# A change to a kernel

A Trainium2 kernel in raw Bass. Each change is traced through the code before it is run; then its result is given, and at the end why.

## The inputs

From the reference program:

~~~python
D_MODEL = 2048
BATCH = 1
SEQ = 256
DEPTH = 2
HEAD_DIM = 128
N_HEADS = D_MODEL // HEAD_DIM
D_MIX = N_HEADS * HEAD_DIM
FOX_HEADS = N_HEADS // 2
NSA_HEADS = N_HEADS - FOX_HEADS
NSA_KV_HEADS = 2
NSA_GROUP = NSA_HEADS // NSA_KV_HEADS
CMP_BLOCK = 32
CMP_STRIDE = 16
SEL_BLOCK = 64
SEL_TOPK = 16
WINDOW = 512
Q_BLOCK = 128
SEL_Q_CHUNK = 16
D_FF = 5632
CONV_WIDTH = 3
ROPE_THETA = 10000.0
FORGET_BIAS_INIT = 3.0
FORCE_BONUS = 1000.0
NEG_INF = -1e30
TINY = 1e-30
EPS = 1e-6
D_IN = 3 * FOX_HEADS * HEAD_DIM + FOX_HEADS + NSA_HEADS * HEAD_DIM + 6 * NSA_KV_HEADS * HEAD_DIM + 3 * NSA_HEADS
kernel_name = "hymba_fox_nsa_convffn_adaln"
_drawn_inputs = setup_inputs
def setup_inputs(seed: int = 0) -> dict:
    key = jax.random.key(seed)
    ks = jax.random.split(key, 20)
    f32 = jnp.float32
    nrm = lambda k, shape, sc: jax.random.normal(k, shape, f32) * sc
    L, D, HD = DEPTH, D_MODEL, HEAD_DIM
    return {
        "x": nrm(ks[0], (BATCH, SEQ, D), 1.0),
        "c": nrm(ks[1], (BATCH, D), 1.0),
        "attn_norm_g": 1.0 + nrm(ks[2], (L, D), 0.01),
        "ffn_norm_g": 1.0 + nrm(ks[3], (L, D), 0.01),
        "w_ada": nrm(ks[4], (L, D, 6 * D), 0.5 * D ** -0.5),
        "b_ada": nrm(ks[5], (L, 6 * D), 0.01),
        "w_in": nrm(ks[6], (L, D, D_IN), D ** -0.5),
        "b_fgate": FORGET_BIAS_INIT + nrm(ks[7], (L, FOX_HEADS), 0.5),
        "cmp_pos_k": nrm(ks[8], (L, CMP_BLOCK, HD), 0.02),
        "cmp_pos_v": nrm(ks[9], (L, CMP_BLOCK, HD), 0.02),
        "w_cmp1_k": nrm(ks[10], (L, CMP_BLOCK * HD, HD), (CMP_BLOCK * HD) ** -0.5),
        "w_cmp2_k": nrm(ks[11], (L, HD, HD), HD ** -0.5),
        "w_cmp1_v": nrm(ks[12], (L, CMP_BLOCK * HD, HD), (CMP_BLOCK * HD) ** -0.5),
        "w_cmp2_v": nrm(ks[13], (L, HD, HD), HD ** -0.5),
        "w_out": nrm(ks[14], (L, D_MIX, D), D_MIX ** -0.5),
        "w_up": nrm(ks[15], (L, D, 2 * D_FF), D ** -0.5),
        "conv_w": nrm(ks[16], (L, CONV_WIDTH, 2 * D_FF), CONV_WIDTH ** -0.5),
        "conv_b": nrm(ks[17], (L, 2 * D_FF), 0.01),
        "w_down": nrm(ks[18], (L, D_FF, D), D_FF ** -0.5),
        "final_norm_g": 1.0 + nrm(ks[19], (D,), 0.01),
    }
def setup_inputs(seed=0):
    import zlib
    import numpy as np
    out = dict(_drawn_inputs(seed))
    spreads = {}
    factors = {'attn_norm_g': 8.0,
     'ffn_norm_g': 8.0,
     'b_ada': 3.967,
     'cmp_pos_k': 8.0,
     'cmp_pos_v': 30.48,
     'conv_b': 8.0,
     'final_norm_g': 34.213}
    for name, (base, spread) in spreads.items():
        noise = np.random.default_rng([zlib.crc32(name.encode()), seed]).standard_normal(out[name].shape)
        drawn = base * np.exp(spread * noise) if base else spread * noise
        out[name] = __import__('jax').numpy.asarray(drawn.astype(out[name].dtype))
    for name, factor in factors.items():
        out[name] = (out[name] * factor).astype(out[name].dtype)
    return out
~~~

## The kernel

This version passes the check below. Parts that the changes do not touch are left out, as marked.

~~~python
from contextlib import ExitStack
import numpy as np
import concourse.bass as bass
from concourse import mybir
ALU = mybir.AluOpType
ACT = mybir.ActivationFunctionType
AX = mybir.AxisListType
F32 = mybir.dt.float32
F32R = mybir.dt.float32r
P = 128
D = 2048
T = 256
TB = T // P
KT = D // P
DEPTH = 2
HD = 128
FOX = 8
NSA = 8
KV = 2
# ... lines 20 to 26 left out
NC = (T - CB) // CS + 1
# ... lines 28 to 33 left out
ZNQ = 3 * FOX
ZKC, ZVC, ZKS, ZVS, ZKW, ZVW = (ZNQ + NSA + KV * n for n in range(6))
ZT = ZNQ + NSA + 6 * KV
SLOTS = 4
ASLOTS = 4
HSLOTS = 2
BANKS = 4
# ... lines 41 to 53 left out
M_SHA, M_SCA, M_GA, M_SHF, M_SCF, M_GF = (KT * n for n in range(6))
# ... lines 55 to 87 left out
    def __init__(self, name, layer, iters, items, groups=0, ktiles=(), first_group=0, after=None, first_chunk=0):
        self.name, self.layer, self.iters, self.items = name, layer, iters, items
        self.groups, self.ktiles, self.first_group = groups, ktiles, first_group
        self.first_chunk = first_chunk
        self.after, self.hands_on = after, False
        if after:
            after.hands_on = True
        self.m_per = sum(x[0] == "M" for x in items)
# ... lines 96 to 99 left out
def weave(groups, steps, adas=()):
# ... lines 101 to 107 left out
def plan():
    four = (4, 4, 4, 4)
    down = (4,) * 8 + (3,) * 4
# ... lines 111 to 114 left out
    def add(name, layer, iters, items, **k):
# ... lines 116 to 120 left out
    for l in range(DEPTH):
        if l == 0:
            add("pre", l, 4, [("P", c, r) for c in range(2) for r in range(KT // 4)])
        nsaa = add("nsaa", l, 3, weave(1, 4, () if l else one), groups=1, ktiles=four)
# ... lines 125 to 129 left out
        nsab = add("nsab", l, 1, items, groups=2, ktiles=four, first_group=3, after=nsaa)
        foxa = add("foxa", l, 1, weave(2, 4, half), groups=2, ktiles=four, after=nsab)
        add("foxb", l, 4, weave(1, 4, heads), groups=1, ktiles=four, first_group=2, after=foxa)
        add("outn", l, 2, weave(2, 2), groups=2, ktiles=(4, 4))
        add("outf", l, 2, weave(2, 2, () if l else (3, 5, 3, 5)), groups=2, ktiles=(4, 4))
        up = add("up", l, 11, weave(2, 4, () if l else (1, 2, 2, 3, 1, 2, 2, 3)), groups=2, ktiles=four)
# ... lines 136 to 142 left out
        x.s0, x.m0, x.a0, x.b0, x.g0, x.r0 = s, m, a, b, g, r
# ... lines 144 to 159 left out
class Chain:
    def __init__(self, eng, sem):
        self.eng, self.sem, self.base, self.k, self.i, self.per = eng, sem, 0, 0, None, 0
    def __call__(self, ins):
# ... lines 164 to 166 left out
        self.eng.wait_ge(self.sem, at)
# ... lines 168 to 178 left out
def trunk(nc, xT, par, pos, consts, w_ada, w_in, w_cmp1_k, w_cmp1_v, w_cmp2_k, w_cmp2_v,
# ... lines 180 to 190 left out
    with ExitStack() as ctx:
# ... lines 192 to 200 left out
        x_sb = place("x_sb", [P, KT, T])
        hb = place("hb", [P, KT, 2 * T], F32R)
        whi = place("whi", [P, HSLOTS, 4, 512], F32R)
        ring = at[0]
        raw = place("raw", [P, SLOTS, 4, 512])
        wlo = place("wlo", [P, SLOTS, 4, 512], F32R, offset=ring)
        par_sb = place("par_sb", [P, V_N])
        mod = place("mod", [P, DEPTH * 6 * KT])
# ... lines 209 to 215 left out
        ub = place("ub", [P, 4, T + 2])
# ... lines 217 to 219 left out
        evb = place("evb", [P, BANKS, T], offset=scratch)
# ... lines 221 to 232 left out
        nrm = place("nrm", [P, KT, T], offset=arena)
# ... lines 234 to 239 left out
        wx = inside("wx", [P, KT, 32])
        wxlo = place("wxlo", [P, KT, 32], F32R, offset=wx_at)
        wxhi = inside("wxhi", [P, KT, 32], F32R)
# ... lines 243 to 275 left out
        ps = ctx.enter_context(nc.psum_tensor("ps", [P, 8, 512], F32))
        sem = {}
        def S(name):
            if name not in sem:
                sem[name] = ctx.enter_context(nc.semaphore(name))
            return sem[name]
        full = [S(f"slot_full{n}") for n in range(SLOTS)]
        ada_full = [S(f"ada_full{n}") for n in range(ASLOTS)]
        acol_ready, sq_added = S("acol_ready"), S("sq_added")
        x_loaded, par_loaded, ext_loaded = S("x_loaded"), S("par_loaded"), S("ext_loaded")
        stored = S("stored")
# ... lines 287 to 293 stand in the diff
        sq_ready, ss_ready, ssb_ready, var_ready, root_ready, t_ready, hh_ready, h_ready = (
            S(n) for n in ("sq_ready", "ss_ready", "ssb_ready", "var_ready", "root_ready", "t_ready",
                           "hh_ready", "h_ready"))
        hhi_ready = S("hhi_ready")
        x_done, cact_ready, ones_ready = S("x_done"), S("cact_ready"), S("ones_ready")
        dve_own, act_own, pool_own = S("dve_own"), S("act_own"), S("pool_own")
        xsq_ready, xhi_ready, xlo_ready, ext_sum, lg_ready, eg_ready, lf_ready, cum_ready, bias_ready = (
            S(n) for n in ("xsq_ready", "xhi_ready", "xlo_ready", "ext_sum", "lg_ready", "eg_ready", "lf_ready",
                           "cum_ready", "bias_ready"))
        xb_ready, gel_ready, cmp_ready, cmpc_ready, vsw_t, vsw_ready = (
            S(n) for n in ("xb_ready", "gel_ready", "cmp_ready", "cmpc_ready",
                           "vsw_t", "vsw_ready"))
        zero_ready, rope_ready, stage_ready, r_ready, s_ready, nb_ready, p_ready, pn_ready = (
            S(n) for n in ("zero_ready", "rope_ready", "stage_ready", "r_ready", "s_ready",
                           "nb_ready", "p_ready", "pn_ready"))
        pt_ready, ptc_ready, pv_ready, ohi_ready, o_done = (
            S(n) for n in ("pt_ready", "ptc_ready", "pv_ready", "ohi_ready", "o_done"))
        def modc(l, tile):
            return mod[:, l * 6 * KT + tile:l * 6 * KT + tile + 1]
        def flat(tile):
            return tile.rearrange("p o t -> p (o t)")
        def rows(w, k0, kn):
            return w[k0 * P:(k0 + kn) * P, :].rearrange("(k p) n -> p k n", p=P)
        def tiles_out(x, i=None):
            n = x.iters if i is None else i
            return n * (4 * x.groups) + (BANKS + 4 * x.g0)
# ... lines 320 to 323 left out
        def _(sp):
            def slot_wait(s, i, x):
                if s < SLOTS:
                    return
                who, counts = {"M": (w_used, nm), "W": (w1_used, nw), "P": (pre_used, na)}[kinds[s - SLOTS]]
# ... lines 329 to 334 left out
            def source(x, i, item):
# ... lines 336 to 340 left out
                if kind == "P":
                    return rows(w_ada, 4 * q, 4)[:, :, bass.ds(i * 1024 + g * 512, 512)]
                k0, kn = sum(x.ktiles[:q]), x.ktiles[q]
                if x.name in ("foxa", "foxb"):
                    return rows(w_in[l], k0, kn)[:, :, bass.ds(i * (512 * x.groups) + (x.first_group + g) * 512, 512)]
                if x.name in ("nsaa", "nsab"):
                    return rows(w_in[l], k0, kn)[:, :, bass.ds(i * 512 + ((x.first_group + g) * 512 + FF0 + FOX), 512)]
                if x.name in ("outn", "outf"):
# ... lines 349 to 353 left out
            def stream(x, i):
                for posn, item in enumerate(y for y in x.items if y[0] != "A"):
                    s = x.s0 + (i if isinstance(i, int) else 1) * x.r_per + posn
                    slot_wait(s, i, x)
                    slot = s % SLOTS
                    src = source(x, i, item)
                    if isinstance(src, list):
                        parts = [(raw[:, slot, :, v * 256:(v + 1) * 256], src[v]) for v in range(2)]
                    else:
                        n_rows = src.shape[1]
                        dst = raw[:, slot].rearrange("p k (j n) -> p (k j) n", n=P) if item[0] == "W" else raw[:, slot]
                        cut = (n_rows + 1) // 2
                        parts = [(dst[:, 0:cut], src[:, 0:cut]), (dst[:, cut:n_rows], src[:, cut:n_rows])]
                    for d_, s_ in parts:
                        sp.dma_start(d_, s_).then_inc(full[slot], 16)
            sp.dma_start(par_sb[:], par).then_inc(par_loaded, 16)
            for x in phases:
                stream(x, 0)
                if x.name == "pre":
                    sp.dma_start(x_sb[:], xT).then_inc(x_loaded, 16)
                if x.name == "nsaa":
# ... lines 375 to 381 left out
                    sp.dma_start(wx[:, :, 0:FOX], rows(w_in[l], 0, KT)[:, :, FF0:FF0 + FOX]).then_inc(ext_loaded, 16)
                    sp.dma_start(wx[:, :, FOX:32], rows(w_in[l], 0, KT)[:, :, NG0:D_IN]).then_inc(ext_loaded, 16)
# ... lines 384 to 391 left out
        def arrived(eng, x, i, posn):
            per, n = x.r_per // SLOTS, ring_pos(x, posn)
            eng.wait_ge(full[n % SLOTS], i * (32 * per) + 32 * (x.s0 // SLOTS + n // SLOTS + 1))
        def k_end(x, q):
            return sum(x.ktiles[:q + 1])
        def early_steps(x):
            if x.name not in ("nsaa", "outn", "outf", "up"):
                return []
            return [n for n, y in enumerate(x.items) if y[0] == "M"][:HSLOTS]
        def following(x):
            name, l = {"foxb": ("outn", x.layer), "outn": ("outf", x.layer), "outf": ("up", x.layer),
                       "down": ("nsaa", x.layer + 1)}.get(x.name, (None, 0))
            return phase(name, l) if name and l < DEPTH else None
        def ada_place(x, c):
            return (6, acc2) if x.name == "pre" and c == 1 else (7, acc)
        def m_pos(x, posn):
            return sum(y[0] == "M" for y in x.items[:posn])
        def m_index(x, i, posn):
# ... lines 410 to 415 stand in the diff
            pe.wait_ge(cact_ready, 1)
            def main_step(x, i, posn):
                _, g, q = x.items[posn]
                m = m_index(x, i, posn)
                slot, high = ring_pos(x, posn) % SLOTS, m_pos(x, posn) % HSLOTS
                pe.wait_ge(lo_ready, m + 1)
                if x.name == "outn":
                    pe.wait_ge(o_done, n_of(x.layer, NSA - 1 + q))
                elif x.name == "outf":
                    pe.wait_ge(o_done, n_of(x.layer, NSA + k_end(x, q)))
                if x.name in ("nsaa", "up"):
                    pe.wait_ge(h_ready, 4 * (2 * x.layer + (x.name == "up")) + q + 1)
                if x.name == "down":
                    pe.wait_ge(act_ready, 1 + FT // 2 * x.layer + (sum(x.ktiles[:q + 1]) + 1) // 2)
                first, last = q == 0, q == len(x.ktiles) - 1
                k0, kn = sum(x.ktiles[:q]), x.ktiles[q]
                rhs = {"down": actb, "outn": ob}.get(x.name, hb)
                for b in range(BANKS):
                    if first:
# ... lines 435 to 443 stand in the diff
                mm.then_inc(w_used, 1)
            def ada_total(x, i, posn, start=True):
                pe.wait_ge(ada_used, a_index(x, i, posn))
                if x.name == "foxa" and m_pos(x, posn) > 3:
                    pe.wait_ge(vsw_ready, x.layer + 1)
                elif x.name == "foxb" and not (isinstance(i, int) and i == 0):
                    pe.wait_ge(o_done, i * 2 + n_of(x.layer, 0))
                bank, sums = ada_place(x, x.items[posn - 1][1])
                for b in range(4):
                    mm = pe.matmul(ps[:, bank, b:b + 1], sums[:, b * P:(b + 1) * P], ones[:, 0:1],
                                   start=start, stop=start)
                if not start:
                    mm = pe.matmul(ps[:, bank, 0:4], ones[:], zeros[:], start=False, stop=True)
                mm.then_inc(ada_sum, 1)
            def ada_half(x, i, posn):
# ... lines 459 to 465 left out
                for b in range(4):
                    if b == 3:
                        pe.wait_ge(ada_used, a_index(x, i, posn + 1))
                    mm = pe.matmul(ps[:, bank, b:b + 1], raw[:, ring_pos(x, posn) % SLOTS, 3, b * P:(b + 1) * P],
                                   cact[:, 4 * r + 3:4 * r + 4], start=False, stop=False)
                mm.then_inc(pre_used, 1)
            def chunk_ends(x, posn):
                for n in range(posn + 1, len(x.items)):
                    if x.items[n][0] == "M":
                        return None
                    if x.items[n][0] == "A" and x.items[n][2] == KT - 1:
                        return n + 1
                return None
            def run(x, after_step=None):
                def body(i):
                    for posn, item in enumerate(x.items):
# ... lines 482 to 488 left out
                        elif item[0] == "P":
                            ada_half(x, i, posn)
                            if item[2] == KT // 4 - 1:
# ... lines 492 to 502 left out
            def norm(n):
                if n:
                    pe.wait_ge(sq_added, BANKS + KT * n)
# ... lines 506 to 510 left out
            def prelude(l, step):
                if step == 0:
                    pe.wait_ge(xlo_ready, l + 1)
                    for k in range(KT):
                        pe.matmul(ps[0:32, 5, :], wxhi[:, k, :], hb[:, k, :], start=k == 0, stop=False)
                        mm = pe.matmul(ps[0:32, 5, T:2 * T], wxlo[:, k, :], hb[:, k, 0:T], start=False, stop=k == KT - 1)
                    mm.then_inc(ext_sum, 1)
                elif step == 2:
                    pe.wait_ge(esum_ready, l + 1)
                    for tb in range(TB):
                        mm = pe.transpose(ps[:, 5, tb * 32:tb * 32 + 32], esum[0:32, tb * P:(tb + 1) * P],
                                          c_sb[0:32, C_ID:C_ID + 32])
                    mm.then_inc(ext_t, 1)
                if step in HIDDEN:
# ... lines 525 to 532 left out
                    for j in range(16):
                        w = raw[:, ring_pos(x, posn) % SLOTS].rearrange("p k (j n) -> p (k j) n", n=P)[:, j, :]
                        mm = pe.matmul(ps[:, 4, 0:KV * NC], w, xb[:, kind, half * 16 + j, :],
                                       start=half == 0 and j == 0, stop=half == 1 and j == 15)
                    mm.then_inc(w1_used, 1)
                if step == 6:
                    pe.wait_ge(lf_ready, l + 1)
                    for tb in range(TB):
                        mm = pe.matmul(ps[0:FOX, 5, P:P + T], lf[:, tb, :],
                                       c_sb[:, C_TRI + tb * T:C_TRI + (tb + 1) * T],
                                       start=tb == 0, stop=tb == TB - 1)
                    mm.then_inc(cum_ready, 1)
                if step == 9:
                    compressed(l, 1)
                if step == 10:
                    pe.wait_ge(bank_free, tiles_out(phase("nsab", l)))
                    pe.wait_ge(cmpc_ready, 2 * l + 2)
                    pe.wait_ge(mod_ready, phase("foxa", l).first_chunk + phase("foxa", l).chunks - 1)
                    for n, tile in enumerate((ZVS, ZVW)):
                        for g in range(KV):
                            for tb in range(TB):
                                dst = ps[:, 6 + n, (g * TB + tb) * P:(g * TB + tb + 1) * P]
                                mm = pe.transpose(dst, z[:, tile + g, tb * P:(tb + 1) * P], ident)
                    mm.then_inc(vsw_t, 1)
            def compressed(l, kind):
                pe.wait_ge(gel_ready, 2 * l + kind + 1)
                if kind == 0:
                    mm = pe.matmul(ps[:, 6, 0:KV * NC], w2[:, 0, :], gel[:], start=True, stop=True)
                else:
                    pe.wait_ge(cmpc_ready, 2 * l + 1)
                    for g in range(KV):
                        mm = pe.matmul(ps[0:NC, 6, g * P:(g + 1) * P], gel[:, g * NC:(g + 1) * NC],
                                       w2[:, 1, :], start=True, stop=True)
                mm.then_inc(cmp_ready, 1)
            def scores(bank, q, keys, n, left=None, right=None):
                for m, (tb, kb) in enumerate(((0, 0), (1, 0), (1, 1))):
                    dst = ps[:, bank, m * P:(m + 1) * P]
                    diag = tb == kb
                    mm = pe.matmul(dst, q[:, tb * P:(tb + 1) * P], keys[:, kb * P:(kb + 1) * P],
                                   start=True, stop=not (left is not None or diag))
                    if left is not None:
                        mm = pe.matmul(dst, left[0:40, tb * P:(tb + 1) * P], right[0:40, kb * P:(kb + 1) * P],
                                       start=False, stop=not diag)
                    if diag:
                        mm = pe.matmul(dst, ident, neg, start=False, stop=True)
# ... lines 578 to 592 left out
            def turn_cs(l, i, j):
# ... lines 594 to 599 left out
                for m in range(2):
                    mm = pe.transpose(ps[:, 4, (m + 2) * P:(m + 3) * P], pr[:, j, 0, m * P:(m + 1) * P], ident)
                mm.then_inc(pt_ready, 1)
            def turn_sw(l, i, j):
                pe.wait_ge(ptc_ready, (i * 2 + j) * 2 + (24 * l + 1))
                pe.transpose(ps[:, 4, 0:P], pr[:, j, 0, 2 * P:3 * P], ident)
                for m in range(3):
                    mm = pe.transpose(ps[:, 4, (m + 1) * P:(m + 2) * P], pr[:, j, 1, m * P:(m + 1) * P], ident)
                mm.then_inc(pt_ready, 1)
            def nsa_values(l, i, j):
# ... lines 610 to 617 left out
                for u in range(2):
                    v, t = vsw[:, u, j], pt[:, u]
                    pe.matmul(ps[:, 7, P:T], v[:, 1, :], t[:, T:3 * P], start=False, stop=False)
                    mm = pe.matmul(ps[:, 7, 0:T], v[:, 0, :], t[:, 0:T], start=False, stop=u == 1)
                mm.then_inc(pv_ready, 1)
# ... lines 623 to 643 left out
            def fox_turn(l, h):
# ... lines 645 to 647 left out
                for m in range(3):
                    mm = pe.transpose(ps[:, 4, (m + 1) * P:(m + 2) * P], pr[:, h % 2, 0, m * P:(m + 1) * P], ident)
                mm.then_inc(pt_ready, 1)
# ... lines 651 to 661 left out
            for l in range(DEPTH):
# ... lines 663 to 666 left out
                run(phase("nsaa", l))
                run(phase("nsab", l), lambda i, step: prelude(l, step))
                run(phase("foxa", l), lambda i, step: prelude(l, 8 + step))
                run(phase("foxb", l), lambda i, step: nsa_heads(l, i, step))
# ... lines 671 to 677 left out
                run(phase("outn", l), lambda i, step: fox_heads(l, 4 * i + step + LEAD))
                run(phase("outf", l), lambda i, step: fox_heads(l, FOX + LEAD) if i == 0 and step == 0 else None)
                norm(2 * l + 1)
                run(phase("up", l))
                run(phase("down", l))
            norm(2 * DEPTH)
        @block.scalar
        def _(act):
            own = Chain(act, act_own)
            act.wait_ge(par_loaded, 16)
            act.activation(cact[:], par_sb[:, V_C:V_C + KT], ACT.Silu).then_inc(cact_ready, 1)
            def split_hi(x, i, posn):
                slot, m = ring_pos(x, posn) % SLOTS, m_pos(x, posn)
                kn = x.ktiles[x.items[posn][2]]
                arrived(act, x, i, posn)
                if not (isinstance(i, int) and i == 0 and x.m0 + m < HSLOTS):
                    act.wait_ge(w_used, i * x.m_per + (x.m0 + m - HSLOTS + 1))
                act.activation(whi[:, m % HSLOTS, 0:kn, :], raw[:, slot, 0:kn, :], ACT.Copy)\
                   .then_inc(hi_ready, 1)
# ... lines 697 to 719 stand in the diff
            def conv_col(l, tile, n):
                return par_sb[:, bass.ds(tile * 3 + (l * V_L + V_CW + n), 1)]
            def out_conv(x, i, g, stage):
                l = x.layer
                G = i * x.groups + g
# ... lines 725 to 733 stand in the diff
                        if b == 0:
                            act.wait_ge(act_ready, G + (n0 + 1))
                        act.wait_ge(bank_free, i * (4 * x.groups) + (BANKS + 4 * (x.g0 + g) + b + 1))
                        act.activation(yb[:, b, :], ub[:, b, 2:T + 2], ACT.Identity,
                                       bias=par_sb[:, bass.ds(tile + (l * V_L + V_CB), 1)],
                                       scale=conv_col(l, tile, 2)).then_inc(conv_y, 1)
                elif stage == 2:
                    act.wait_ge(conv_done, G * 1 + (n0 + 2))
                    act.activation(yb[:, 0:2, :], yb[:, 0:2, :], ACT.Silu).then_inc(silu_done, 1)
                else:
                    act.wait_ge(prod_done, G * 1 + (n0 + 1))
                    act.activation(actb[:, bass.ds(G * 2, 2), 0:T], yb[:, 0:2, :], ACT.Copy).then_inc(acthi, 1)
            def evac(x, i, g, stage):
                (out_conv if x.name == "up" else out_plain)(x, i, g, stage)
            def run(x, beside=None):
                def body(i, first):
                    for posn, item in enumerate(x.items):
                        if item[0] == "M":
                            if not (first and posn in early_steps(x)):
                                split_hi(x, i, posn)
                            _, g, q = item
                            if beside and x.name == "outn":
# ... lines 756 to 758 left out
                            elif q < 4 and not first:
                                evac(x, i - 1, x.groups - 1, q)
                            elif q < 4 and x.after:
                                evac(x.after, x.after.iters - 1, x.after.groups - 1, q)
                            if beside and x.name != "outn":
                                beside(i, m_pos(x, posn))
                if x.m_per:
# ... lines 766 to 769 left out
                    if x.name in ("foxb", "outn"):
                        beside(x.iters, 0)
                    if not x.hands_on:
                        for stage in range(4):
                            evac(x, x.iters - 1, x.groups - 1, stage)
            def norm(n):
                final = n == 2 * DEPTH
                l = n // 2
                if n == 0:
                    act.wait_ge(x_loaded, 16)
                    act.activation(nrm[:], x_sb[:], ACT.Square).then_inc(xsq_ready, 1)
# ... lines 781 to 800 left out
            def prelude(l, step):
                if step == 0:
                    act.wait_ge(ext_loaded, EXT * (l + 1))
                    act.activation(wxhi[:], wx[:], ACT.Copy).then_inc(xhi_ready, 1)
                elif step == 2:
                    act.wait_ge(ext_sum, l + 1)
                    act.activation(esum[0:32, :], ps[0:32, 5, T:2 * T], ACT.Copy).then_inc(ehalf_ready, 1)
# ... lines 808 to 824 left out
            def stage(l, i, j):
# ... lines 826 to 836 left out
            def copy_cs(l, i, j):
                act.wait_ge(pt_ready, i * 4 + (24 * l + 2 * j + 1))
                act.activation(ptc[:], ps[:, 4, 0:TB * P], ACT.Copy)
                act.activation(pt[:, 0, 0:T], ps[:, 4, T:2 * T], ACT.Copy).then_inc(ptc_ready, 1)
# ... lines 841 to 879 left out
            def fox_copy(l, h):
                act.wait_ge(pt_ready, 24 * l + 2 * NSA + h + 1)
                act.activation(vf1[:, h % 2, :], ps[:, 4, 0:P], ACT.Copy)
                act.activation(pt[:, h % 2, :], ps[:, 4, P:4 * P], ACT.Copy).then_inc(ptc_ready, 1)
            def fox_high(l, h):
                act.wait_ge(pv_ready, n_of(l, NSA + h + 1))
                act.activation(hb[:, h, 0:T], ps[:, 7, 0:T], ACT.Copy).then_inc(ohi_ready, 1)
# ... lines 887 to 890 left out
            for l in range(DEPTH):
# ... lines 892 to 904 left out
                run(phase("outf", l))
                split_hi(phase("up", l), 0, 1)
                norm(2 * l + 1)
                run(phase("up", l))
                run(phase("down", l))
                if l + 1 < DEPTH:
                    split_hi(phase("nsaa", l + 1), 0, 1)
            norm(2 * DEPTH)
        @block.vector
        def _(dve):
            own = Chain(dve, dve_own)
            dve.sem_inc(bank_free, BANKS)
            dve.sem_inc(conv_done, 1)
            dve.sem_inc(sq_added, BANKS)
# ... lines 919 to 922 left out
            def split_lo(x, i, posn):
                kn = x.ktiles[x.items[posn][2]]
                slot, high = ring_pos(x, posn) % SLOTS, m_pos(x, posn) % HSLOTS
                dve.wait_ge(hi_ready, m_index(x, i, posn) + 1)
                dve.tensor_tensor(wlo[:, slot, 0:kn, :], raw[:, slot, 0:kn, :],
                                  whi[:, high, 0:kn, :].bitcast(F32), ALU.subtract).then_inc(lo_ready, 1)
# ... lines 929 to 931 left out
            def ada_step(x, i, posn):
                kind, _, kt = x.items[posn]
                if kind == "A":
                    n = sum(y[0] == "A" for y in x.items[:posn])
                    slot, per = n % ASLOTS, x.b_per // ASLOTS
                    dve.wait_ge(ada_full[slot], i * (16 * per) + 16 * (x.b0 // ASLOTS + n // ASLOTS + 1))
                    tiles = [(kt, ada_raw[:, slot, :])]
# ... lines 939 to 942 left out
                for n, (k, tile) in enumerate(tiles):
                    c = cact[:, k:k + 1]
                    if k == 0:
                        a = dve.tensor_scalar(sums[:], tile, c, None, ALU.mult)
                    else:
                        dve.wait_ge(ada_used, a_index(x, i, posn) + n)
                        a = dve.scalar_tensor_tensor(out=sums[:], in0=tile, scalar=c, in1=sums[:],
                                                     op0=ALU.mult, op1=ALU.add)
                    a.then_inc(ada_used, 1)
            def ada_out(x, i, c):
                first = x.first_chunk + c
                dve.wait_ge(ada_sum, i * x.chunks + (first + 1))
                col = i * (4 * x.chunks) + first * 4
                bank, _ = ada_place(x, c)
                dve.tensor_tensor(mod[:, bass.ds(col, 4)], ps[:, bank, 0:4],
                                  par_sb[:, bass.ds(col + V_BA, 4)], ALU.add).then_inc(mod_ready, 1)
# ... lines 959 to 979 stand in the diff
                        dve.wait_ge(sq_ready, n)
                        dve.wait_ge(sq_added, n + (BANKS - 1))
                        dve.tensor_tensor(ssum[:], ssum[:], evb[:, b, :], ALU.add).then_inc(sq_added, 1)
            def conv_col(l, tile, n):
                return par_sb[:, bass.ds(tile * 3 + (l * V_L + V_CW + n), 1)]
            def out_conv(x, i, g, stage):
# ... lines 986 to 998 stand in the diff
                            if tap == 1:
                                dve.wait_ge(conv_y, G * 4 + (4 * n0 + b + 1))
                            a = dve.scalar_tensor_tensor(out=yb[:, b, :], in0=ub[:, b, tap:T + tap],
                                                         scalar=conv_col(l, tile, tap), in1=yb[:, b, :],
                                                         op0=ALU.mult, op1=ALU.add)
                            if tap == 1:
                                if b == BANKS - 1:
                                    own(a)
                            elif b == BANKS - 1:
                                a.then_inc(conv_done, 1)
# ... lines 1009 to 1015 stand in the diff
                       .then_inc(act_ready, 1)
            def evac(x, i, g, stage):
                (out_conv if x.name == "up" else out_plain)(x, i, g, stage)
            def run(x, beside=None, waits=0):
                ends_late = x.m_per and x.chunks and x.items[-1][0] == "A"
                def body(i, first):
                    pending = None if first or not ends_late else (x, i - 1, x.chunks - 1)
                    if first and late:
                        pending = late.pop()
                    step = None
                    for posn, item in enumerate(x.items):
                        if item[0] == "M":
# ... lines 1028 to 1030 left out
                            if not (first and posn in early_steps(x)):
                                split_lo(x, i, posn)
                            _, g, q = item
                            if beside and x.name == "outn":
# ... lines 1035 to 1037 left out
                            elif q < 4 and not first:
                                evac(x, i - 1, x.groups - 1, q)
                            elif q < 4 and x.after:
                                evac(x.after, x.after.iters - 1, x.after.groups - 1, q)
                            if first and g == 0 and q == len(x.ktiles) - 1 and x.name in ("outf", "down"):
                                own(dve.memset(ssum[:], 0.0))
# ... lines 1044 to 1046 left out
                            if beside and x.name != "outn":
                                beside(i, step, False)
                        elif item[0] == "A":
                            ada_step(x, i, posn)
                            if item[2] == KT - 1:
                                pending = (x, i, item[1])
                        elif item[0] == "P":
# ... lines 1054 to 1056 left out
                            elif item[1:] == (0, 0) and not first:
                                ada_out(x, i - 1, 1)
                    if beside and x.m_per:
                        beside(i, step, True)
                    assert pending is None or ends_late or not x.m_per
                if not x.m_per:
                    for n, (start, end) in enumerate(zip((0,) + PRE_CUTS, PRE_CUTS + (x.iters,))):
                        repeat(dve, start, end, lambda i: body(i, start == 0))
                        if end == x.iters:
                            ada_out(x, x.iters - 1, 1)
# ... lines 1067 to 1074 stand in the diff
                if following(x):
                    split_lo(following(x), 0, 0)
                if x.name in ("foxb", "outn"):
                    beside(x.iters, 0, False)
                if not x.hands_on:
                    for stage in range(4):
                        evac(x, x.iters - 1, x.groups - 1, stage)
                    flush()
            late = []
            def flush():
                if late:
                    ada_out(*late.pop())
            def norm(n):
                final = n == 2 * DEPTH
                if n == 0:
                    def part(step):
                        if step == 0:
                            dve.wait_ge(xsq_ready, 1)
                            dve.tensor_reduce(ssum[:], nrm[:].rearrange("p k t -> p t k"), AX.X, ALU.add)\
# ... lines 1094 to 1104 left out
                    early(phase("nsaa", 0))
# ... lines 1106 to 1108 left out
                else:
                    column_scale(n)
                    root(n)
                    for q in range(4):
                        normed(n, q)
                        if not final and q == 1:
                            split_lo(phase("up", n // 2) if n % 2 else phase("nsaa", n // 2), 0, 1)
# ... lines 1116 to 1119 left out
            def root(n):
                dve.wait_ge(ssb_ready, n + 1)
                dve.tensor_scalar(var[:], ps[:, 5, 0:T], 1.0 / D, EPS, ALU.mult, ALU.add).then_inc(var_ready, 1)
                dve.wait_ge(root_ready, n + 1)
                own(dve.reciprocal(rstd[:], rstd[:]))
            def normed(n, q):
                dve.tensor_tensor(nrm[:, 4 * q:4 * q + 4, :], x_sb[:, 4 * q:4 * q + 4, :],
                                  rstd[:].unsqueeze(1).broadcast_to([P, 4, T]), ALU.mult).then_inc(t_ready, 1)
            def column_scale(n):
# ... lines 1129 to 1133 left out
                dve.scalar_tensor_tensor(out=acol[:], in0=mod[:, l * 6 * KT + scl:l * 6 * KT + scl + KT], scalar=1.0,
                                         in1=par_sb[:, l * V_L + gain:l * V_L + gain + KT],
                                         op0=ALU.add, op1=ALU.mult).then_inc(acol_ready, 1)
# ... lines 1137 to 1141 left out
            def rope(t0, n):
                zz = z[:, t0:t0 + n, :]
                half = HD // 2
                for a, b in ((0, half), (half, 0)):
                    sin = c_sb[b:b + half, C_SIN:C_SIN + T].unsqueeze(1).broadcast_to([half, n, T])
                    last = dve.tensor_tensor(rtmp[a:a + half, 0:n, :], z[b:b + half, t0:t0 + n, :], sin, ALU.mult)
# ... lines 1148 to 1161 left out
            def prelude(l, step, after):
                if after:
                    return
                if step == 0:
                    dve.wait_ge(xhi_ready, l + 1)
                    dve.tensor_tensor(wxlo[:], wx[:], wxhi[:].bitcast(F32), ALU.subtract).then_inc(xlo_ready, 1)
                    dve.wait_ge(bank_free, tiles_out(phase("nsaa", l)))
# ... lines 1169 to 1172 left out
                elif step == 2:
                    dve.wait_ge(ehalf_ready, l + 1)
                    dve.tensor_tensor(esum[0:32, :], ps[0:32, 5, 0:T], esum[0:32, :], ALU.add).then_inc(esum_ready, 1)
                elif step == 4:
# ... lines 1177 to 1180 left out
                    dve.tensor_scalar(lg[:, :, FOX:32], e[:, :, FOX:32], 1.0, None, ALU.mult).then_inc(lg_ready, 1)
# ... lines 1182 to 1190 left out
                elif step == 8:
# ... lines 1192 to 1196 left out
                    dve.tensor_scalar(Lb[32:32 + FOX, :], cum, 1.0, None, ALU.mult).then_inc(bias_ready, 1)
# ... lines 1198 to 1200 left out
                elif step == 10:
                    dve.wait_ge(bank_free, tiles_out(phase("nsab", l)))
# ... lines 1203 to 1212 left out
            def nsa_top(l, i, j):
# ... lines 1214 to 1223 left out
                dve.tensor_scalar(nb[:, 1:3, :], mx[:, 1:3, :], -SCALE, None, ALU.mult).then_inc(nb_ready, 1)
# ... lines 1225 to 1260 left out
            def fox_top(l, h):
# ... lines 1262 to 1265 left out
                dve.tensor_scalar(nb[:, 1, :], mx[:, 1, :], -SCALE, None, ALU.mult).then_inc(nb_ready, 1)
# ... lines 1267 to 1282 left out
            for l in range(DEPTH):
# ... lines 1284 to 1300 left out
                dve.wait_ge(bank_free, tiles_out(phase("outf", l)))
# ... lines 1302 to 1306 left out
                dve.wait_ge(bank_free, tiles_out(phase("down", l)))
# ... lines 1308 to 1310 left out
        def _(pool):
            own = Chain(pool, pool_own)
# ... lines 1313 to 1378 left out
~~~

## The check

Each version is built for the chip and then run in the instruction-level simulator with its race detector on. The run must end, and the outputs must be finite and agree with the reference within bounds. A version can fail by a data race, a semaphore race, a deadlock, NaN or inf, wrong values, a read of memory that it has not written, or a refusal by the build. The simulator fills memory that was never written with NaN and refuses most reads of bytes that still belong to an earlier tile.

## Change 1, to the kernel above

~~~diff
--- before.py
+++ after.py
@@ -287,7 +287,7 @@
         w_used, w1_used, ada_used, pre_used = S("w_used"), S("w1_used"), S("ada_used"), S("pre_used")
         hi_ready, lo_ready = S("hi_ready"), S("lo_ready")
         ada_sum, mod_ready = S("ada_sum"), S("mod_ready")
-        bank_full, half_out, bank_free = S("bank_full"), S("half_out"), S("bank_free")
+        bank_full, bank_free = S("bank_full"), S("bank_free")
         conv_y, conv_done, silu_done, prod_done, acthi, act_ready = (
             S(n) for n in ("conv_y", "conv_done", "silu_done", "prod_done", "acthi", "act_ready"))
         ehalf_ready, esum_ready, ext_t = S("ehalf_ready"), S("esum_ready"), S("ext_t")
@@ -410,6 +410,11 @@
             return i * x.m_per + (x.m0 + sum(y[0] == "M" for y in x.items[:posn]))
         def a_index(x, i, posn):
             return i * x.a_per + (x.a0 + tiles_of_ada(x.items[:posn]))
+        def full_bank(eng, x, i, g, b):
+            if b < BANKS - 1:
+                eng.wait_ge(bank_full, i * (3 * x.groups) + (3 * (x.g0 + g) + b + 1))
+            else:
+                eng.wait_ge(w_used, i * x.m_per + (x.m0 + (g + 1) * (x.m_per // x.groups)))
         @block.tensor
         def _(pe):
             pe.wait_ge(ones_ready, 1)
@@ -435,9 +440,10 @@
                         pe.wait_ge(bank_free, i * (4 * x.groups) + (4 * (x.g0 + g) + b + 1))
                     for k in range(kn):
                         w = slice(b * P, (b + 1) * P)
-                        pe.matmul(ps[:, b, :], whi[:, high, k, w], rhs[:, k0 + k, :],
+                        pe.matmul(ps[:, b, 0:T], whi[:, high, k, w], rhs[:, k0 + k, 0:T],
                                   start=first and k == 0, stop=False)
-                        mm = pe.matmul(ps[:, b, T:2 * T], wlo[:, slot, k, w], rhs[:, k0 + k, 0:T],
+                        pe.matmul(ps[:, b, 0:T], whi[:, high, k, w], rhs[:, k0 + k, T:2 * T], start=False, stop=False)
+                        mm = pe.matmul(ps[:, b, 0:T], wlo[:, slot, k, w], rhs[:, k0 + k, 0:T],
                                        start=False, stop=last and k == kn - 1)
                     if last and b < BANKS - 1:
                         mm.then_inc(bank_full, 1)
@@ -697,23 +703,17 @@
             def early(x):
                 for posn in early_steps(x):
                     split_hi(x, 0, posn)
-            def full_bank(x, i, g, b):
-                if b < BANKS - 1:
-                    act.wait_ge(bank_full, i * (3 * x.groups) + (3 * (x.g0 + g) + b + 1))
-                else:
-                    act.wait_ge(w_used, i * x.m_per + (x.m0 + (g + 1) * (x.m_per // x.groups)))
             def out_plain(x, i, g, stage):
-                squares = x.name in ("outf", "down")
-                if stage == 0:
+                if stage == 0 and x.name in ("nsaa", "nsab", "foxa", "foxb"):
+                    first = 4 * (x.first_group + g) + (ZNQ if x.name in ("nsaa", "nsab") else 0)
                     for b in range(BANKS):
-                        full_bank(x, i, g, b)
-                        act.wait_ge(bank_free, i * (4 * x.groups) + (4 * (x.g0 + g) + b + 1))
-                        if squares:
-                            act.wait_ge(sq_added, i * (BANKS * x.groups) + (x.r0 + BANKS * g + b + 1))
-                        act.activation(evb[:, b, :], ps[:, b, T:2 * T], ACT.Copy).then_inc(half_out, 1)
-                elif stage == 1 and squares:
+                        full_bank(act, x, i, g, b)
+                        act.activation(flat(z[:, bass.ds(i * (4 * x.groups) + (first + b), 1), :]), ps[:, b, 0:T],
+                                       ACT.Copy).then_inc(bank_free, 1)
+                elif stage == 1 and x.name in ("outf", "down"):
                     for b in range(BANKS):
                         act.wait_ge(bank_free, i * (4 * x.groups) + (4 * (x.g0 + g) + b + 1 + BANKS))
+                        act.wait_ge(sq_added, i * (BANKS * x.groups) + (x.r0 + BANKS * g + b + 1))
                         tile = i * (BANKS * x.groups) + (BANKS * g + b)
                         act.activation(evb[:, b, :], flat(x_sb[:, bass.ds(tile, 1), :]), ACT.Square)\
                            .then_inc(sq_ready, 1)
@@ -725,9 +725,9 @@
                 n0 = (x.layer) * (FT // 2)
                 if stage == 0:
                     for b in range(BANKS):
-                        full_bank(x, i, g, b)
+                        full_bank(act, x, i, g, b)
                         act.wait_ge(conv_done, G * 1 + (n0 + 1))
-                        act.activation(ub[:, b, 2:T + 2], ps[:, b, T:2 * T], ACT.Copy).then_inc(half_out, 1)
+                        act.activation(ub[:, b, 2:T + 2], ps[:, b, 0:T], ACT.Copy).then_inc(bank_free, 1)
                 elif stage == 1:
                     for b in range(BANKS):
                         tile = G * 2 + (b % 2 + (b // 2) * FT)
@@ -959,21 +959,14 @@
                 dve.wait_ge(mod_ready, i * x.chunks + (first + 1))
             def out_plain(x, i, g, stage):
                 l = x.layer
-                if stage == 0:
+                if stage == 0 and x.name in ("outn", "outf", "down"):
                     for b in range(BANKS):
-                        n = i * (4 * x.groups) + (4 * (x.g0 + g) + b + 1)
-                        dve.wait_ge(half_out, n)
-                        tile = i * (4 * x.groups) + (4 * (x.first_group + g) + b)
-                        if x.name in ("nsaa", "nsab", "foxa", "foxb"):
-                            at_ = tile + (ZNQ if x.name in ("nsaa", "nsab") else 0)
-                            dve.tensor_tensor(flat(z[:, bass.ds(at_, 1), :]), ps[:, b, 0:T], evb[:, b, :], ALU.add)\
-                               .then_inc(bank_free, 1)
-                        else:
-                            own(dve.tensor_tensor(evb[:, b, :], ps[:, b, 0:T], evb[:, b, :], ALU.add))
-                            gate_ = mod[:, bass.ds(tile + (6 * KT * l + (M_GF if x.name == "down" else M_GA)), 1)]
-                            xt = flat(x_sb[:, bass.ds(tile, 1), :])
-                            dve.scalar_tensor_tensor(out=xt, in0=evb[:, b, :], scalar=gate_, in1=xt,
-                                                     op0=ALU.mult, op1=ALU.add).then_inc(bank_free, 1)
+                        full_bank(dve, x, i, g, b)
+                        tile = i * (4 * x.groups) + (4 * g + b)
+                        gate_ = mod[:, bass.ds(tile + (6 * KT * l + (M_GF if x.name == "down" else M_GA)), 1)]
+                        xt = flat(x_sb[:, bass.ds(tile, 1), :])
+                        dve.scalar_tensor_tensor(out=xt, in0=ps[:, b, 0:T], scalar=gate_, in1=xt,
+                                                 op0=ALU.mult, op1=ALU.add).then_inc(bank_free, 1)
                 elif stage == 1 and x.name in ("outf", "down"):
                     for b in range(BANKS):
                         n = i * (BANKS * x.groups) + (x.r0 + BANKS * g + b + 1)
@@ -986,13 +979,7 @@
                 l = x.layer
                 G = i * x.groups + g
                 n0 = l * (FT // 2)
-                if stage == 0:
-                    for b in range(BANKS):
-                        n = i * (4 * x.groups) + (4 * (x.g0 + g) + b + 1)
-                        dve.wait_ge(half_out, n)
-                        u = ub[:, b, 2:T + 2]
-                        dve.tensor_tensor(u, ps[:, b, 0:T], u, ALU.add).then_inc(bank_free, 1)
-                elif stage == 1:
+                if stage == 1:
                     for tap in (1, 0):
                         for b in range(BANKS):
                             tile = G * 2 + (b % 2 + (b // 2) * FT)
@@ -1009,7 +996,7 @@
                 elif stage == 2:
                     dve.wait_ge(silu_done, G * 1 + (n0 + 1))
                     dve.tensor_tensor(yb[:, 0:2, :], yb[:, 0:2, :], yb[:, 2:4, :], ALU.mult).then_inc(prod_done, 1)
-                else:
+                elif stage == 3:
                     dve.wait_ge(acthi, G * 1 + (n0 + 1))
                     hi = actb[:, bass.ds(G * 2, 2), 0:T]
                     dve.tensor_tensor(actb[:, bass.ds(G * 2, 2), T:2 * T], yb[:, 0:2, :], hi.bitcast(F32), ALU.subtract)\
@@ -1067,8 +1054,7 @@
                         beside(n)
                     return
                 body(0, True)
-                per = waits + (BANKS * x.groups if x.name in ("outn", "outf", "down") else 0)
-                per += x.groups * (x.name == "up")
+                per = waits + x.groups * (x.name == "up")
                 own.loop(1, x.iters, per, lambda i: body(i, False))
                 if ends_late:
                     late.append((x, x.iters - 1, x.chunks - 1))
~~~

### Trace

1. Hunks in order.
- Semaphores: `half_out` goes; the rest of that list stays.
- `full_bank(eng, x, i, g, b)` moves to the shared scope; it waits on `bank_full` (banks 0-2) or `w_used` (bank 3).
- PE: three matmuls per k now target `ps[:, b, 0:T]` (hi·hi, hi·lo, lo·hi); columns T:2T of banks 0-3 go unused.
- ACT `out_plain`: writes `z` from PSUM and increments `bank_free` for nsaa, nsab, foxa, foxb. The `sq_added` wait moves to stage 1, before the Square into `evb`.
- ACT `out_conv`: writes `ub` and increments `bank_free`.
- DVE `out_plain`: only outn, outf, down; PSUM goes straight into `x_sb` without `evb` and without `own`.
- DVE `out_conv`: stage 0 goes; `else` becomes `elif stage == 3`.
- DVE loop: `per` loses the BANKS*groups term.

2. PSUM arithmetic. For nsaa with ktiles (4,4,4,4), bank b: q=0,k=0 issues `start=first and k == 0` on 0:T, which clears the bits of the bank and overwrites 256 columns. The next 2 matmuls for k=0 and the 45 for k=1..15 have `start=False` and add on the same columns. The last, lo·hi at q=3,k=3, has `stop=last and k == kn - 1`. The Trainium skill says that a matmul without the first flag adds where the bit is set, and every column of 0:T was set by the first. One group per bank is open, since the groups sit in banks 0-3 separately. The sum equals the old two halves added. `rhs[..., T:2*T]` is the low half that the old 512-wide operand also streamed, so its readiness waits (`h_ready`, `o_done`, `act_ready`) still apply.

3. Who frees the banks? `bank_free` starts at 4 from `dve.sem_inc(bank_free, BANKS)`. It is now incremented by ACT in six-phase stretches and by DVE in others. Can a DVE increment in outn be mistaken for a late foxb increment by ACT? PE's first outn step waits `4*(g0+g)+b+1` for b=0..3, so after b=3 it has seen 4*g0+4, the entire foxb total. `bank_full` for outn comes only in the q=1 step. DVE's `full_bank` waits on that, so its first increment follows all of ACT's. For outf to up and down to the next nsaa the argument is the same with the engines exchanged: first step waits all four banks, `bank_full` comes at the last q. The increments never overlap across engines.

4. New reads of PSUM. ACT b=0..2 waits `bank_full >= 3*(g0+g)+b+1`; b=3 waits `w_used >= m0+(g+1)*(m_per//groups)`. For nsaa l=0, i=0, g=0: 1, 2, 3, then m0+4. A middle trip i=1: 4, 5, 6, m0+8. Last i=2: 7, 8, 9, m0+12. Each is attached to the last matmul of that bank, or a later one. PE rewrites bank b only after its `bank_free` count. The read is bracketed on both sides, and a bank has only one reader engine in a phase.

5. `z` indices. Old: i*4*groups + 4*(first_group+g)+b + ZNQ. New: i*4*groups + (first+b), with the same terms in `first`. nsab: 4*3+24 = 36 upward, the same. outn, outf and down drop `first_group`, which is 0 by default in their `add` calls. Equal addresses.

6. `z` ordering with a new writer. Could DVE consumers have leaned on program order? The printed ones wait: `dve.wait_ge(bank_free, tiles_out(phase("nsaa", l)))` in step 0, the nsab total in step 10, and PE step 10 likewise. tiles_out includes the initial 4, so it means every tile landed. The waits in front of the fox score matmuls are among the lines left out; they already had to order PE after another engine through a semaphore. For overwriting: `z` may share the arena with `nrm`; ACT's first nsaa write follows `bank_full`, PE having waited `h_ready` for q=0..3, which follows the readers of `nrm`.

7. `x_sb` read-modify-write on DVE without `own`. outn writes tile t, outf adds to it again. DVE queue order would not be enough, since the Trainium skill says a same-engine read after write needs a semaphore. Here the outn write increments `bank_free`; PE waits for outn's frees before outf's first step; `bank_full` returns to DVE. That cycle gives the needed order. Within one group the tiles differ.

8. Operands of the new `scalar_tensor_tensor`: `in0` in PSUM, `in1` and the pointer scalar in SBUF, output in SBUF. The Trainium skill allows VectorE one PSUM tensor input, and pointer scalars do not count. All start at partition 0. ACT copies from PSUM to SBUF are also legal.

9. `evb` squares. Outf, g=0: ACT waits `bank_free` 4*g0+b+5, the DVE update of that tile, then `sq_added >= r0+b+1`, with 4 preset. DVE's stage 1 waits `sq_ready` n and `sq_added` n+3. Next group asks r0+4+b+1, met by the adds of the preceding group, which DVE issued an iteration step earlier. The WAR guard moved with the write. No cycle: DVE stage 0 now needs only PE, ACT stage 1 needs DVE stage 0, DVE stage 1 needs ACT.

10. `ub` in up. ACT waits `conv_done >= G+n0+1` before writing (G=0: the preset 1). It then waits for its own `bank_free` at BANKS+4*(g0+g)+b+1 before `yb`, so its copy has landed. DVE taps wait `conv_y` at tap 1, which follows that wait; tap 0 comes after `own(a)`. The DVE add that was removed had no other reader. Columns 0:2 of `ub` are untouched as before.

11. Removed waits and `own` counts. Gone: ACT's `bank_free` pre-wait, DVE's `half_out` wait, the `own` per outn/outf/down bank. `per = waits + x.groups * (x.name == "up")`: up keeps one `own` per group through tap 1, b=3. The ssum memset's `own` runs only when `first`, outside the loop. A zero `per` already occurred for nsaa. Whether fox work on DVE beside outn had leaned on the removed `own` waits lies in lines left out; nothing printed shows it.

12. Deadlock at phase ends. At foxb's end, ACT drains group by `full_bank`; DVE's split of outn's first tile needs `hi_ready` only, and PE waits `bank_free`, which ACT supplies. In nsab, ACT evacuates nsaa at q=0 before `beside`, so DVE's step 0 wait is met. No loop of waits forms.

13. Weighing: no fault is found in the printed lines. The riskiest new access is the unguarded-looking `x_sb` update read straight from PSUM, closed by `full_bank(dve, x, i, g, b)` together with PE's `bank_free` wait. What remains is hidden reliance on the dropped waits. The forecast is a pass.

Verdict before the run: it passes the check (chance of passing: 86 in 100).

### Result

The version passed the check.

## Why change 1 passed

A near version deadlocked:

~~~text
DeadlockException: Deadlock detected!
simulate(): machine quiescent with 7 timeline(s) still parked — deadlock:
  Core 0: ACT waits for DVE, DVE waits for ACT.
  The program has branches, so an instruction said to be still to come may never run.
  Core 0: ACT is stuck at I-10032 (Activation, kernel.py:742): conv_done (Sem125) is 1 and must be >= 2. DVE I-13358 (TensorScalarPtr, kernel.py:988) would add 1, but comes 11 instructions after I-13340, where DVE is stuck; 7 more instructions would add to it.
[cut]
~~~

From that version to this one:

~~~diff
--- before.py
+++ after.py
@@ -997,5 +997,5 @@
                     dve.wait_ge(silu_done, G * 1 + (n0 + 1))
                     dve.tensor_tensor(yb[:, 0:2, :], yb[:, 0:2, :], yb[:, 2:4, :], ALU.mult).then_inc(prod_done, 1)
-                else:
+                elif stage == 3:
                     dve.wait_ge(acthi, G * 1 + (n0 + 1))
                     hi = actb[:, bass.ds(G * 2, 2), 0:T]
~~~

The easiest place to break was the chain of branches in DVE's `out_conv`. The change deletes its `if stage == 0:` branch, but `evac` still calls it with every stage from 0 to 3. `elif stage == 3:` makes the stage 0 call do nothing.

The near version kept `else:`, so stage 0 also fell into the last branch. For layer 0, G=0, that branch waits `acthi` for 1. ACT adds to `acthi` only in its own stage 3. Before that, in stage 2, ACT waits `act.wait_ge(conv_done, G * 1 + (n0 + 2))`, which is 2. The preset gives 1, and the next increment comes from DVE's stage 1, behind the stuck stage 0.

The message agrees: ACT waits for DVE and DVE for ACT, and `conv_done` "is 1 and must be >= 2". DVE I-13358, which would add 1, comes after I-13340, where DVE is stuck. That I-13340 is the stage 0 subtract waiting on `acthi` is likely, since the rest of the message is cut. The rule comes from the code's own waits and the in-order queue of the message.

The new data path also holds: `full_bank` orders each PSUM read behind the last matmul, and PE's `bank_free` wait orders the rewrite.

On a chip. No chip run of this version is shown, and a pass in the simulator leaves that open.

The trace in hindsight. The forecast was right, but no step closed the deciding risk. Step 1 lists "`else` becomes `elif stage == 3`" and no later step asks what stage 0 would otherwise run. Step 12's "No loop of waits forms" is true, yet it examines only phase ends.

Step 3 is false in "six-phase stretches": per layer ACT frees the banks in nsaa, nsab, foxa and foxb, a stretch of four, and then in up alone.

Steps 6 and 11 rested partly on left-out lines: the waits before the fox scores, and fox work on DVE beside outn. Step 6's shared arena and step 11's "A zero `per` already occurred for nsaa" were guesses. The pass settles the first two doubts for the simulator.

To carry over. When a change removes one branch of a stage dispatcher whose callers still pass that stage, check that the removed stage does not fall into a trailing `else:`, and follow the waits it would meet there.
